# A change to a kernel

A Trainium2 kernel in raw Bass. Each change is traced through the code before it is run; then its result is given, and at the end why.

## The inputs

From the reference program:

~~~python
D_MODEL = 1024
BATCH = 1
SEQ = 512
DEPTH = 1
D_RNN = 1280
N_RNN_BLOCKS = 10
RNN_BLOCK = D_RNN // N_RNN_BLOCKS
RNN_CONV_WIDTH = 4
LRU_C = 8.0
N_HEADS = 8
HEAD_DIM = 128
D_ATTN = N_HEADS * HEAD_DIM
Q_BLOCK = 128
D_FF = 3 * D_MODEL
FFN_CONV_WIDTH = 3
RMS_EPS = 1e-6
SPLIT_SIZES = (D_RNN, D_RNN, D_ATTN, D_ATTN, D_ATTN, N_HEADS, 2 * D_MODEL)
D_IN = sum(SPLIT_SIZES)
N_MOD = 6
kernel_name = "hybrid_rglru_fox_convffn_adaln"
_drawn_inputs = setup_inputs
def setup_inputs(seed: int = 0) -> dict:
    key = jax.random.key(seed)
    ks = iter(jax.random.split(key, 40))
    nrm = lambda shape, s: jax.random.normal(next(ks), shape, jnp.float32) * s
    L = DEPTH
    a0 = jax.random.uniform(next(ks), (L, D_RNN), jnp.float32, 0.9, 0.999)
    return {
        "x": nrm((BATCH, SEQ, D_MODEL), 1.0),
        "c": nrm((BATCH, D_MODEL), 1.0),
        "w_ada": nrm((L, D_MODEL, N_MOD * D_MODEL), D_MODEL ** -0.5),
        "b_ada": nrm((L, N_MOD * D_MODEL), 0.01),
        "g_norm1": 1.0 + nrm((L, D_MODEL), 0.02),
        "w_in": nrm((L, D_MODEL, D_IN), D_MODEL ** -0.5),
        "w_rnn_conv": nrm((L, RNN_CONV_WIDTH, D_RNN), RNN_CONV_WIDTH ** -0.5),
        "b_rnn_conv": nrm((L, D_RNN), 0.01),
        "w_lru_a": nrm((L, N_RNN_BLOCKS, RNN_BLOCK, RNN_BLOCK), RNN_BLOCK ** -0.5),
        "b_lru_a": nrm((L, D_RNN), 0.01),
        "w_lru_i": nrm((L, N_RNN_BLOCKS, RNN_BLOCK, RNN_BLOCK), RNN_BLOCK ** -0.5),
        "b_lru_i": nrm((L, D_RNN), 0.01),
        "lru_lambda": jnp.log(a0) - jnp.log1p(-a0),
        "b_fgate": 3.0 + nrm((L, N_HEADS), 0.1),
        "w_proj_rnn": nrm((L, D_RNN, D_MODEL), D_RNN ** -0.5),
        "w_proj_attn": nrm((L, D_ATTN, D_MODEL), D_ATTN ** -0.5),
        "w_out": nrm((L, D_MODEL, D_MODEL), D_MODEL ** -0.5),
        "g_norm2": 1.0 + nrm((L, D_MODEL), 0.02),
        "w_ffn_up": nrm((L, D_MODEL, 2 * D_FF), D_MODEL ** -0.5),
        "w_ffn_conv": nrm((L, FFN_CONV_WIDTH, D_FF), FFN_CONV_WIDTH ** -0.5),
        "b_ffn_conv": nrm((L, D_FF), 0.01),
        "w_ffn_down": nrm((L, D_FF, D_MODEL), D_FF ** -0.5),
        "w_ada_final": nrm((D_MODEL, 2 * D_MODEL), D_MODEL ** -0.5),
        "b_ada_final": nrm((2 * D_MODEL,), 0.01),
        "g_final": 1.0 + nrm((D_MODEL,), 0.02),
    }
def setup_inputs(seed=0):
    import zlib
    import numpy as np
    out = dict(_drawn_inputs(seed))
    spreads = {}
    factors = {'b_ada': 3.691,
     'g_norm1': 5.088,
     'b_rnn_conv': 8.0,
     'b_lru_a': 35.389,
     'b_lru_i': 31.582,
     'b_fgate': 64.0,
     'g_norm2': 4.952,
     'b_ffn_conv': 37.322,
     'b_ada_final': 5.46,
     'g_final': 9.714}
    for name, (base, spread) in spreads.items():
        noise = np.random.default_rng([zlib.crc32(name.encode()), seed]).standard_normal(out[name].shape)
        drawn = base * np.exp(spread * noise) if base else spread * noise
        out[name] = __import__('jax').numpy.asarray(drawn.astype(out[name].dtype))
    for name, factor in factors.items():
        out[name] = (out[name] * factor).astype(out[name].dtype)
    return out
~~~

## The kernel

This version passes the check below. Parts that the changes do not touch are left out, as marked.

~~~python
import concourse.bass as bass
from concourse import mybir
from contextlib import ExitStack
FP32 = mybir.dt.float32
F32R = mybir.dt.float32r
BF16 = mybir.dt.bfloat16
ACT = mybir.ActivationFunctionType
ALU = mybir.AluOpType
AX_X = mybir.AxisListType.X
ds = bass.ds
P = 128
T = 512
NB = T // P
D = 1024
KD = D // P
DR = 1280
NR = DR // P
H = 8
DFF = 3 * D
NF = DFF // P
EPS = 1e-6
LRU_C = 8.0
MASKED = -1e30
RING = 2
ARENA_KB = 206
COL_XR, COL_GR = 0, DR
COL_Q = 2 * DR
COL_K, COL_V = COL_Q + D, COL_Q + 2 * D
COL_FL = COL_Q + 3 * D
COL_MR = COL_FL + H
COL_MA = COL_MR + D
C_RNN = 0
C_MIX = C_RNN + NR
C_ATT = C_MIX + 2 * KD
C_PRA = C_ATT + 4 * H // 2
C_OUT = C_PRA + KD // 2
C_UP = C_OUT + KD // 2
C_DOWN = C_UP + NF
C_END = C_DOWN + NF // 2
V_BADA = 0
V_G1 = V_BADA + 5 * KD
V_CW = V_G1 + KD
V_ROWS_A = V_CW + 4 * NR
V_CB = V_ROWS_A
V_BA, V_BI, V_LAM = V_CB + NR, V_CB + 2 * NR, V_CB + 3 * NR
V_G2 = V_LAM + NR
V_ROWS_B = V_G2 + KD
V_FW = V_ROWS_B
V_FB = V_FW + 3 * NF
V_END = V_FB + NF
M_SH1, M_SC1, M_GT1, M_SH2, M_SC2 = (KD * v for v in range(5))
N_COLS, N_START = 10, 4
def hybrid_block(nc, x, c, w_ada, b_ada, g_norm1, w_in, w_rnn_conv, b_rnn_conv, w_lru_a, b_lru_a,
# ... lines 54 to 57 left out
    with ctx:
        def sem(name):
            return ctx.enter_context(nc.semaphore(name))
        KB = 1024
        base = -(-nc.sbuf_base // 32) * 32
        ctx.enter_context(nc.sbuf_tensor("arena", [P, ARENA_KB * KB // 4], FP32))
        def at(name, kb, shape, dtype=FP32):
            return nc.alloc_sbuf_tensor_at(name, shape, dtype, offset=base + int(kb * KB))
        HI, LO = 0, 1
        h = at("h", 0, [P, 2, KD, T], F32R)
        wsplit = at("wsplit", 32, [P, RING, 2, 2048], F32R)
        wraw = at("wraw", 64, [P, RING, 2048])
# ... lines 70 to 130 left out
        def cols(a, n):
            return small[:, a:a + n]
# ... lines 133 to 138 left out
        lam_a, lam_e, lam_t, lam_u, lam_p = (cols(56 + NR * j, NR) for j in range(5))
        sp_m8, sp_m16, sp_p8 = (cols(106 + NR * j, NR) for j in range(3))
# ... lines 141 to 144 left out
        ps = ctx.enter_context(nc.psum_tensor("ps", [P, 8, T], FP32))
        xT_dram = nc.dram_tensor("xT_dram", [P, KD, T], FP32).ap()
        nF_dram = nc.dram_tensor("nF_dram", [H, T], FP32).ap()
        w_in_v = w_in[0].rearrange("(k p) n -> p k n", p=P)
# ... lines 149 to 173 left out
        w_hi = sem("w_hi")
        w_lo = sem("w_lo")
# ... lines 176 to 183 left out
        lam_step = sem("lam_step")
        lam_exp = sem("lam_exp")
# ... lines 186 to 192 left out
        xT_copied = sem("xT_copied")
# ... lines 194 to 197 left out
        ada_part = sem("ada_part")
# ... lines 199 to 210 left out
        exp_done = sem("exp_done")
# ... lines 212 to 276 left out
        def landed(c0, i=0, stride=2):
            return 16 * (c0 // 2 + 1) + 8 * stride * i
        def whole(c0, i=0, stride=2):
            return c0 + RING + 1 + stride * i
        def first(c0, i=0, stride=2):
            return c0 + 1 - (2 * KD if c0 >= C_ATT - 4 else 0) + stride * i
        def wait_from(eng, s, value):
            if not isinstance(value, int) or value > 0:
                eng.wait_ge(s, value)
        S_AT = [(2, 0), (4, 0), (2, P), (3, 0)]
        S_ORDER = (0, 2, 3, 1)
        S_READY = (2, 2, 3, 4)
        P_AT = [0, P, 3 * P, 6 * P]
        PT_EVAC = [(5, 0, 4 * P, 0), (6, 0, 4 * P, 4 * P), (4, 2 * P, 2 * P, 8 * P)]
        PT_AT = {0: (5, 0, 0), 1: (6, 0, 4 * P), 3: (6, 3 * P, 7 * P), 2: (4, 2 * P, 8 * P)}
        SCALE = float(P) ** -0.5
        block = ctx.enter_context(nc.Block())
        @block.sync
        def _(sp):
            def load(c0, i, src, k, n, stride=2):
                s = c0 % 2
                sp.wait_ge(w_lo, c0 + 1 + stride * i)
                sp.dma_start(wraw[:, s, 0:k * n].rearrange("p (k n) -> p k n", k=k), src)\
                  .then_inc(w_loaded[s], 16)
            def load_ada(idx, src):
                for s in range(2):
                    sp.wait_ge(ada_part, 8 * idx + 4 * s - 20)
                    sp.dma_start(ada_raw[:, s], src[:, 4 * s:4 * s + 4, :]).then_inc(ada_loaded[s], 16)
            def cols_of(v, col, n):
                return v[:, :, ds(col, n)]
            def load_first(n):
                if n >= 6:
                    sp.wait_ge(ada_mm, 1)
                sp.dma_start(ada_first[:, n % 6],
                             cols_of(w_ada_v, T * (n // 2), T)[:, 4 * (n % 2):4 * (n % 2) + 4, :])\
                  .then_inc(ada_first_loaded[n], 16)
            sp.dma_start(ccol, c[0].rearrange("(k p) -> p k", p=P), allow_slow_non_contiguous=True)\
              .then_inc(c_loaded, 16)
            load_first(0)
            load_first(1)
            for b in range(NB):
                sp.dma_start(x_nat[:, b], x_v[:, b]).then_inc(x_loaded[b], 16)
            for n in range(2, 6):
                load_first(n)
            load(C_RNN, 0, cols_of(w_in_v, COL_XR, 256), KD, 256)
            load_first(6)
            load_first(7)
            load(C_RNN + 1, 0, cols_of(w_in_v, COL_GR, 256), KD, 256)
            def load_lru(blocks):
                sp.dma_start(lru_raw[:, 0], w_la_v[:, blocks, :]).then_inc(lru_loaded, 16)
                sp.dma_start(lru_raw[:, 1], w_li_v[:, blocks, :]).then_inc(lru_loaded, 16)
            sp.wait_ge(ada_mm, 2)
            load_lru(ds(0, 2))
            with sp.Fori(1, NR // 2) as i:
                load(C_RNN, i, cols_of(w_in_v, COL_XR + 256 * i, 256), KD, 256)
                load(C_RNN + 1, i, cols_of(w_in_v, COL_GR + 256 * i, 256), KD, 256)
                sp.wait_ge(lru_lo, 1 + i)
# ... lines 334 to 342 left out
            def load_nF(i4):
                row = nF_dram.rearrange("(a h) t -> a (h t)", a=1)[:, ds(i4 * (T // 2), 2 * T)]
                sp.dma_start(nFb[:, :, :].rearrange("p h t -> p (h t)"), row.broadcast_to([P, 2 * T]))\
                  .then_inc(nF_loaded, 16)
# ... lines 347 to 369 left out
            def load_up(i):
                load(C_UP, i, cols_of(w_up_v, 256 * i, 256), KD, 256)
                load(C_UP + 1, i, cols_of(w_up_v, DFF + 256 * i, 256), KD, 256)
# ... lines 373 to 395 left out
        def _(pool):
            pool.memset(ident[:, :], 0.0).then_inc(consts, 1)
            pool.memset(maskb[:, :], 0.0).then_inc(consts, 1)
            pool.wait_ge(consts, 2)
            pool.affine_select(out=ident[:, :], in_=ident[:, :], compare_op=ALU.not_equal, fill=1.0,
                               base=0, pattern=[[-1, P]], channel_multiplier=1).then_inc(consts, 1)
            pool.affine_select(out=maskb[:, :], in_=maskb[:, :], compare_op=ALU.is_ge, fill=MASKED,
                               base=0, pattern=[[-1, P]], channel_multiplier=1).then_inc(consts, 1)
            pool.wait_ge(consts, 4)
            pool.tensor_copy(identb[:, :], ident[:, :]).then_inc(consts, 1)
            pool.memset(ones[:, :], 1.0).then_inc(consts, 1)
            pool.memset(onesrow[:, :], 1.0).then_inc(consts, 1)
            with pool.Fori(0, NR // 2) as i:
                for t in range(2):
                    pool.wait_ge(sig_done, 4 * i + t + 1)
                    pool.wait_ge(conv_tap, 6 * i + 3 * t + 3)
                    pool.tensor_tensor(ig[:, t], ig[:, t], xc[:, t], ALU.mult).then_inc(ix_done, 1)
                for t in range(2):
                    pool.wait_ge(gelu_done, 2 * i + t + 1)
                    pool.wait_ge(scan_done, 2 * i + t + 1)
                    pool.tensor_tensor(gl[:, t], gl[:, t], th[:, t], ALU.mult).then_inc(y_done, 1)
            for n in range(2 * NB - 1):
                b, cs = n // 2, slice(T * (n % 2), T * (n % 2) + T)
                pool.wait_ge(o_mul, n + 1)
                pool.tensor_tensor(o_nat[:, b, cs], o_nat[:, b, cs], bc[:, 1, cs], ALU.add).then_inc(o_add, 1)
        @block.scalar
        def _(ae):
            def hi(c0, i=0, n=2048, stride=2):
                s = c0 % 2
                ae.wait_ge(w_loaded[s], landed(c0, i, stride))
                ae.wait_ge(w_used, c0 + 1 + stride * i)
                ae.activation(wsplit[:, s, HI, 0:n], wraw[:, s, 0:n], ACT.Copy).then_inc(w_hi, 1)
            def rows(a, r0, src, n):
                ae.dma_start(vrows[r0:r0 + n, a], src).then_inc(vec_loaded, 16)
            def as_rows(v):
                return v.rearrange("(r p) -> r p", p=P)
# ... lines 432 to 442 left out
            rows(2, V_FB - V_ROWS_B, as_rows(b_ffn_conv[0]), NF)
            ae.dma_start(fw[:, :, :], w_in_v[:, :, COL_FL:COL_FL + H]).then_inc(small_loaded, 16)
            ae.dma_start(bfg[:, :], b_fgate[0].rearrange("(h a) -> h a", a=1)).then_inc(small_loaded, 16)
            for b in range(NB):
# ... lines 447 to 449 left out
            for k in range(KD):
                ae.wait_ge(xT_mm, k + 1)
                ae.activation(xT_out[:, k], ps[:, 2 + k % 4, :], ACT.Copy).then_inc(xT_copied, 1)
            ae.wait_ge(xT_copied, KD)
            ae.dma_start(xT_dram, xT_out[:, :, :]).then_inc(xT_stored, 16)
            ae.wait_ge(ms1_mean, 1)
            ae.activation(rs1, ss1, ACT.Sqrt).then_inc(ms1_sqrt, 1)
            ae.wait_ge(lam_step, 1)
            ae.activation(lam_e, lam_a, ACT.Exp).then_inc(lam_exp, 1)
            ae.wait_ge(small_loaded, 32)
            ae.activation(fws[:, HI].rearrange("p k h -> p (k h)"),
# ... lines 461 to 467 left out
            def conv_first(i, t):
                wait_from(ae, xr_part, 4 * i + 2 * t - 2)
                wait_from(ae, ix_done, 2 * i + t - 1)
                if t == 0:
                    ae.wait_ge(tile0, first(C_RNN, i))
                else:
                    ae.wait_ge(w_used, whole(C_RNN, i))
                ae.activation(xc[:, t], ps[:, t, :], ACT.Identity,
                              scale=vec[:, ds(V_CW + 3 * NR + t + 2 * i, 1)],
                              bias=vec[:, ds(V_CB + t + 2 * i, 1)]).then_inc(conv0, 1)
            def lru_high(i):
                ae.wait_ge(lru_loaded, 32 + 32 * i)
                wait_from(ae, gate_mm, 4 * i)
                ae.activation(lru_w[:, HI].rearrange("p a n d -> p (a n d)"),
                              lru_raw[:, :].rearrange("p a n d -> p (a n d)"), ACT.Copy)\
                  .then_inc(lru_hi, 1)
            def gates_first(i):
                wait_from(ae, y_part, 4 * i)
                for t in range(2):
                    if t == 0:
                        ae.wait_ge(tile0, first(C_RNN + 1, i))
                    else:
                        ae.wait_ge(w_used, whole(C_RNN + 1, i))
                    ae.activation(gl[:, t], ps[:, 2 + t, :], ACT.Gelu_apprx_tanh).then_inc(gelu_done, 1)
                ae.wait_ge(gate_mm, 4 * i + 4)
# ... lines 493 to 498 left out
            def gates_exp(i, pair=(0, 1)):
                for t in pair:
                    ae.wait_ge(sig_done, 4 * i + 3 + t)
                    for dst, col, fn in ((av, sp_m8, ACT.Exp), (ev, sp_m16, ACT.Exp), (th, sp_p8, ACT.Tanh)):
                        ae.activation(dst[:, t], rg[:, t], fn, scale=col[:, ds(2 * i + t, 1)])\
                          .then_inc(exp_done, 1)
            def gates_sqrt(i):
                for t in range(2):
                    ae.wait_ge(q_done, 2 * i + t + 1)
                    ae.activation(ev[:, t], ev[:, t], ACT.Sqrt).then_inc(sqrt_done, 1)
            def rnn_step(i, inner=True):
                if inner:
                    hi(C_RNN + 1, i)
                    gates_first(i - 1)
                conv_first(i, 0)
                if inner:
                    gates_exp(i - 1)
                conv_first(i, 1)
                hi(C_RNN + 2, i)
                lru_high(i)
                if inner:
                    gates_sqrt(i - 1)
            rnn_step(0, inner=False)
            with ae.Fori(1, NR // 2) as i:
                rnn_step(i)
            def branch_gate(j, c0, i=0):
                ae.wait_ge(w_used, whole(c0, i))
                ae.activation(merged_a[:, j], ps[:, 0 if c0 != C_MIX + 1 else 1, :], ACT.Sigmoid)\
                  .then_inc(sigr_done, 1)
            i = NR // 2 - 1
            hi(C_MIX + 1, 0, KD * P)
            gates_first(i)
            gates_exp(i, (0,))
# ... lines 532 to 547 left out
            def qk_hi(i, t, which):
                c0 = C_ATT + which
                if t == 0:
                    ae.wait_ge(tile0, first(c0, i, 4))
                else:
                    ae.wait_ge(w_used, whole(c0, i, 4))
                ae.activation(qk[:, t, which, HI], ps[:, t, :], ACT.Copy,
                              scale=SCALE if which == 0 else 1.0).then_inc(att_hi, 1)
            def v_hi(i, half):
                if half == 0:
                    ae.wait_ge(tile0, first(C_ATT + 2, i, 4))
                else:
                    ae.wait_ge(w_used, whole(C_ATT + 2, i, 4))
                ae.activation(vh[:, HI, 2 * half:2 * half + 2].rearrange("p b d -> p (b d)"),
                              ps[:, half, :], ACT.Copy).then_inc(att_hi, 1)
            def gate_a(i, t):
                if t == 0:
                    ae.wait_ge(tile0, first(C_ATT - 1, i, 4))
                else:
                    ae.wait_ge(w_used, whole(C_ATT - 1, i, 4))
                ae.activation(sig_a[:, 2 * (i - 1) + t], ps[:, t, :], ACT.Sigmoid).then_inc(siga_done, 1)
            def exps(i, t):
                for turn, qb in enumerate(S_ORDER):
                    pr = prob[:, t, P_AT[qb]:P_AT[qb] + P * (qb + 1)]
                    ae.wait_ge(s_max, 8 * (i - 1) + 4 * t + turn + 1)
                    ae.activation(pr, pr, ACT.Exp, bias=nmx[:, t, qb:qb + 1],
                                  accum_out=psum_row[:, t, qb:qb + 1]).then_inc(p_exp, 1)
            def probs_hi(i, t):
                for g, (bank, a, n, to) in enumerate(PT_EVAC):
                    ae.wait_ge(t_mm, 6 * (i - 1) + 3 * t + g + 1)
                    ae.activation(pt[:, HI, to:to + n], ps[:, bank, a:a + n], ACT.Copy).then_inc(pt_hi, 1)
            def y_hi(i, t):
                ae.wait_ge(pv_mm, 2 * (i - 1) + t + 1)
                ae.activation(yatt[:, HI, 2 * (i - 1) + t], ps[:, 7, :], ACT.Copy).then_inc(ya_hi, 1)
            def att_step(i):
                hi(C_ATT, i, stride=4)
# ... lines 584 to 629 left out
            def x1_rows(half):
                for b in range(NB):
                    ae.wait_ge(x1n_mm, 4 * half + b + 1)
                    ae.activation(x1_nat[:, b, T * half:T * half + T], ps[:, 4 + b, :], ACT.Copy)\
                      .then_inc(x1n_done, 1)
# ... lines 635 to 657 left out
            def down_hi(c0, i=0):
                hi(c0, i)
                for u in range(2):
                    n = 2 * (c0 - C_DOWN) + u
                    ae.wait_ge(act_done, n + 1 + 4 * i)
                    ae.activation(act_s[:, 2 * (c0 % 2) + u, HI], act[:, n + 4 * i], ACT.Copy)\
                      .then_inc(act_hi, 1)
# ... lines 665 to 698 left out
        def _(ve):
            F = FP32
            def lo(c0, i=0, n=2048, stride=2):
                s = c0 % 2
                ve.wait_ge(w_hi, c0 + 1 + stride * i)
                ve.tensor_tensor(wsplit[:, s, LO, 0:n], wraw[:, s, 0:n],
                                 wsplit[:, s, HI, 0:n].bitcast(F), ALU.subtract).then_inc(w_lo, 1)
            def ada(idx):
                first_ones = isinstance(idx, int) and idx < N_START
                if not (first_ones and idx == 2):
                    ve.wait_ge(ada_mm, idx)
                for k in range(KD):
                    if first_ones:
                        if k % 4 == 0:
                            ve.wait_ge(ada_first_loaded[2 * idx + k // 4], 16)
                        w = ada_first[:, (2 * idx + k // 4) % 6, k % 4]
                    else:
                        if k % 4 == 0:
                            ve.wait_ge(ada_loaded[k // 4], 16 * (idx - N_START) + 16)
                        w = ada_raw[:, k // 4, k % 4]
                    if k == 0:
                        ve.tensor_scalar(ada_acc[:, :], w, cact[:, 0:1], None, ALU.mult)\
                          .then_inc(ada_part, 1)
                    else:
                        ve.wait_ge(ada_part, 8 * (idx - 2) + k)
                        ve.scalar_tensor_tensor(ada_acc[:, :], w, cact[:, k:k + 1], ada_acc[:, :],
                                                ALU.mult, ALU.add).then_inc(ada_part, 1)
            def ada_store(idx, bank=6):
                ve.wait_ge(ada_mm, idx + 1)
                ve.tensor_tensor(ada_diag[:, :].rearrange("p (j n) -> p j n", j=4),
                                 ps[:, bank, :].rearrange("p (j n) -> p j n", j=4),
                                 ident[:, :].rearrange("p (a n) -> p a n", a=1).broadcast_to([P, 4, P]),
                                 ALU.mult).then_inc(ada_pick, 1)
                ve.wait_ge(ada_pick, idx + 1)
                m = mod[:, ds(4 * idx, 4)]
                ve.tensor_reduce(m, ada_diag[:, :].rearrange("p (j n) -> p j n", j=4), AX_X, ALU.add)\
                  .then_inc(ada_sum, 1)
                ve.wait_ge(ada_sum, idx + 1)
                ve.tensor_tensor(m, m, vec[:, ds(V_BADA + 4 * idx, 4)], ALU.add).then_inc(ada_out, 1)
            def ada_store_row(idx):
                ve.wait_ge(ada_mm, idx + 1)
                row = bc[:, :, :].rearrange("p v d -> p (v d)")[:, ds(T * idx - T * N_COLS, T)]
                ve.tensor_tensor(row, ps[:, 6, :], row, ALU.add).then_inc(ada_out, 1)
# ... lines 742 to 749 left out
                  .then_inc(cact_row, 1)
            ve.wait_ge(ms1_sum, NB)
            ve.tensor_scalar(ss1, ss1, 1.0 / D, EPS, ALU.mult, ALU.add).then_inc(ms1_mean, 1)
            ve.wait_ge(ms1_sqrt, 1)
            ve.reciprocal(rs1, rs1).then_inc(rs1_done, 1)
            ve.wait_ge(rs1_done, 1)
            for b in range(NB):
                ve.tensor_scalar(diag1[:, P * b:P * b + P], ident[:, :], rs1[:, b:b + 1], None, ALU.mult)\
                  .then_inc(diag1_done, 1)
            ve.wait_ge(vec_mm, 1)
            ve.tensor_copy(vec[:, :], ps[:, 0, 0:V_END]).then_inc(vec_ok, 1)
            ve.wait_ge(vec_ok, 1)
            lam = vec[:, V_LAM:V_LAM + NR]
            ve.scalar_tensor_tensor(lam_a, lam, -1.0, lam, ALU.mult, ALU.min).then_inc(lam_step, 1)
            ada_store(0)
            ada(2)
            n = 1
            def lam_do(ins):
                nonlocal n
                ins.then_inc(lam_step, 1)
                n += 1
                ve.wait_ge(lam_step, n)
            ve.wait_ge(lam_exp, 1)
            lam_do(ve.tensor_scalar(lam_t, lam_e, 2.0, None, ALU.add))
            lam_do(ve.reciprocal(lam_t, lam_t))
            lam_do(ve.tensor_tensor(lam_t, lam_t, lam_e, ALU.mult))
            lam_do(ve.tensor_tensor(lam_u, lam_t, lam_t, ALU.mult))
            lam_do(ve.tensor_scalar(lam_p, lam_u, 2.0 / 17, 2.0 / 15, ALU.mult, ALU.add))
            for d in (13, 11, 9, 7, 5, 3, 1):
                lam_do(ve.tensor_tensor(lam_p, lam_p, lam_u, ALU.mult))
                lam_do(ve.tensor_scalar(lam_p, lam_p, 2.0 / d, None, ALU.add))
            lam_do(ve.tensor_tensor(lam_p, lam_p, lam_t, ALU.mult))
            lam_do(ve.tensor_scalar(lam_u, lam, -1.0, 0.0, ALU.mult, ALU.max))
            lam_do(ve.tensor_tensor(lam_p, lam_p, lam_u, ALU.add))
            lam_do(ve.tensor_scalar(sp_m8, lam_p, -LRU_C, None, ALU.mult))
            lam_do(ve.tensor_scalar(sp_m16, lam_p, -2 * LRU_C, None, ALU.mult))
            lam_do(ve.tensor_scalar(sp_p8, lam_p, LRU_C, None, ALU.mult))
            ada_store(1, 1)
            ada_store(2)
            ve.wait_ge(fw_hi, 1)
            ve.tensor_tensor(fws[:, LO].rearrange("p k h -> p (k h)"), fw[:, :, :].rearrange("p k h -> p (k h)"),
                             fws[:, HI].rearrange("p k h -> p (k h)").bitcast(F), ALU.subtract).then_inc(fw_lo, 1)
            lo(C_RNN)
            ada(3)
            lo(C_RNN + 1)
            ada_store(3, 1)
            ve.wait_ge(ada_out, 4)
            ve.scalar_tensor_tensor(gs1, mod[:, M_SC1:M_SC1 + KD], 1.0, vec[:, V_G1:V_G1 + KD],
                                    ALU.add, ALU.mult).then_inc(gs_done, 1)
            ve.wait_ge(gs_done, 1)
            ve.wait_ge(rs1_mm, 1)
            ve.wait_ge(xT_copied, KD)
            def h_low(k):
                ve.wait_ge(h_hi, k + 1)
                ve.scalar_tensor_tensor(h[:, LO, k], htmp[:, k % 2], mod[:, M_SH1 + k:M_SH1 + k + 1],
                                        h[:, HI, k].bitcast(F), ALU.add, ALU.subtract).then_inc(h_lo, 1)
            for k in range(KD):
                wait_from(ve, h_lo, k - 1)
# ... lines 808 to 812 left out
            def conv(i, t):
                ve.wait_ge(conv0, 2 * i + t + 1)
                for d in range(1, 4):
                    if d > 1:
                        ve.wait_ge(conv_tap, 6 * i + 3 * t + d - 1)
                    ve.scalar_tensor_tensor(xc[:, t, d:T], ps[:, t, 0:T - d],
                                            vec[:, ds(V_CW + (3 - d) * NR + t + 2 * i, 1)], xc[:, t, d:T],
                                            ALU.mult, ALU.add).then_inc(conv_tap, 1)
            def xr_split(i, t):
                wait_from(ve, gate_mm, 4 * i)
                ve.wait_ge(conv_tap, 6 * i + 3 * t + 3)
                ve.tensor_copy(xrs[:, t, HI], xc[:, t]).then_inc(xr_part, 1)
                ve.wait_ge(xr_part, 4 * i + 2 * t + 1)
                ve.tensor_tensor(xrs[:, t, LO], xc[:, t], xrs[:, t, HI].bitcast(F), ALU.subtract)\
                  .then_inc(xr_part, 1)
            def lru_low(i):
                ve.wait_ge(lru_hi, 1 + i)
                ve.tensor_tensor(lru_w[:, LO].rearrange("p a n d -> p (a n d)"),
                                 lru_raw[:, :].rearrange("p a n d -> p (a n d)"),
                                 lru_w[:, HI].rearrange("p a n d -> p (a n d)").bitcast(F), ALU.subtract)\
                  .then_inc(lru_lo, 1)
            def decay(i, t):
                ve.wait_ge(exp_done, 6 * i + 3 * t + 3)
                ve.scalar_tensor_tensor(ev[:, t], ev[:, t], 1.0, th[:, t], ALU.add, ALU.mult)\
                  .then_inc(q_done, 1)
            def recur(i, t):
                ve.wait_ge(sqrt_done, 2 * i + t + 1)
                ve.wait_ge(ix_done, 2 * i + t + 1)
                ve.tensor_tensor(ig[:, t], ev[:, t], ig[:, t], ALU.mult).then_inc(u_done, 1)
                ve.wait_ge(u_done, 2 * i + t + 1)
                ve.tensor_tensor_scan(th[:, t], av[:, t], ig[:, t], 0.0, ALU.mult, ALU.add)\
                  .then_inc(scan_done, 1)
            def y_split(i, t):
                ve.wait_ge(y_done, 2 * i + t + 1)
                ve.tensor_copy(yrnn[:, HI, 2 * i + t], gl[:, t]).then_inc(y_part, 1)
                ve.wait_ge(y_part, 4 * i + 2 * t + 1)
                ve.tensor_tensor(yrnn[:, LO, 2 * i + t], gl[:, t], yrnn[:, HI, 2 * i + t].bitcast(F),
                                 ALU.subtract).then_inc(y_part, 1)
            def rnn_step(i, inner=True):
                if inner:
                    lo(C_RNN + 1, i)
                conv(i, 0)
                xr_split(i, 0)
                if inner:
                    decay(i - 1, 0)
                    decay(i - 1, 1)
                conv(i, 1)
                xr_split(i, 1)
                lo(C_RNN + 2, i)
                lru_low(i)
                if inner:
                    recur(i - 1, 0)
                    recur(i - 1, 1)
                    y_split(i - 1, 0)
                    y_split(i - 1, 1)
            rnn_step(0, inner=False)
            ve.wait_ge(xT_stored, 16)
            ve.wait_ge(h_tmp, KD)
            with ve.Fori(1, NR // 2) as i:
                rnn_step(i)
            def gate_product(j, c0, i=0):
                ve.wait_ge(sigr_done, j + 1)
                ve.wait_ge(w_used, whole(c0, i))
                ve.tensor_tensor(merged_a[:, j], ps[:, 2 if c0 != C_MIX + 15 else 3, :], merged_a[:, j], ALU.mult)\
                  .then_inc(mixa_done, 1)
            i = NR // 2 - 1
# ... lines 879 to 888 left out
            ve.wait_ge(consts, 7)
            ve.tensor_scalar(fl1[:, :], ps[0:H, 3, :], bfg[:, 0:1], None, ALU.add).then_inc(fl_step, 1)
            ve.wait_ge(fl_step, 1)
            ve.scalar_tensor_tensor(fl2[:, :], fl1[:, :], -1.0, fl1[:, :], ALU.mult, ALU.min).then_inc(fl_step, 1)
            ve.wait_ge(fl_act, 1)
            ve.tensor_scalar(fl2[:, :], fl2[:, :], 1.0, None, ALU.add).then_inc(fl_step, 1)
            ve.tensor_scalar(fl1[:, :], fl1[:, :], 0.0, None, ALU.min).then_inc(fl_step, 1)
            ve.wait_ge(fl_act, 2)
            ve.wait_ge(fl_step, 4)
            ve.tensor_tensor(fl1[:, :], fl2[:, :], fl1[:, :], ALU.subtract).then_inc(fl_step, 1)
            ve.wait_ge(fl_step, 5)
            ve.tensor_tensor_scan(nF[:, :], onesrow[:, :], fl1[:, :], 0.0, ALU.mult, ALU.add)\
# ... lines 901 to 914 left out
            def qk_lo(i, t, which):
                n0 = 1 + 2 * which + t
                ve.wait_ge(att_hi, n0 + 6 * i)
                ve.scalar_tensor_tensor(qk[:, t, which, LO], ps[:, t, :], SCALE if which == 0 else 1.0,
                                        qk[:, t, which, HI].bitcast(F), ALU.mult, ALU.subtract)\
                  .then_inc(att_lo, 1)
            def v_lo(i, half):
                ve.wait_ge(att_hi, 5 + half + 6 * i)
                sl = slice(2 * half, 2 * half + 2)
                ve.tensor_tensor(vh[:, LO, sl].rearrange("p b d -> p (b d)"), ps[:, half, :],
                                 vh[:, HI, sl].rearrange("p b d -> p (b d)").bitcast(F), ALU.subtract)\
                  .then_inc(att_lo, 1)
            def scores_add(i, t):
                if t == 0:
                    ve.wait_ge(nF_loaded, 16 * i)
                for turn, qb in enumerate(S_ORDER):
                    n = P * (qb + 1)
                    bank, a = S_AT[qb]
                    pr = prob[:, t, P_AT[qb]:P_AT[qb] + n]
                    ve.wait_ge(s_mm, 8 * (i - 1) + 4 * t + S_READY[turn])
                    ve.scalar_tensor_tensor(pr, ps[:, bank, a:a + n], nFq[:, qb, ds(2 * (i - 1) + t, 1)],
                                            nFb[:, t, 0:n], ALU.subtract, ALU.add).then_inc(s_add, 1)
                    ve.wait_ge(s_add, 8 * (i - 1) + 4 * t + turn + 1)
                    ve.tensor_reduce(nmx[:, t, qb:qb + 1], pr, AX_X, ALU.max, negate=True).then_inc(s_max, 1)
            def probs_norm(i, t):
                ve.wait_ge(p_exp, 8 * (i - 1) + 4 * t + 4)
                ve.reciprocal(rsum[:, t], psum_row[:, t]).then_inc(p_rec, 1)
                ve.wait_ge(p_rec, 2 * (i - 1) + t + 1)
                for qb in range(NB):
                    pr = prob[:, t, P_AT[qb]:P_AT[qb] + P * (qb + 1)]
                    ve.tensor_scalar(pr, pr, rsum[:, t, qb:qb + 1], None, ALU.mult).then_inc(p_norm, 1)
            def probs_lo(i, t):
                for g, (bank, a, n, to) in enumerate(PT_EVAC):
                    ve.wait_ge(pt_hi, 6 * (i - 1) + 3 * t + g + 1)
                    ve.tensor_tensor(pt[:, LO, to:to + n], ps[:, bank, a:a + n],
                                     pt[:, HI, to:to + n].bitcast(F), ALU.subtract).then_inc(pt_lo, 1)
            def y_lo(i, t):
                ve.wait_ge(ya_hi, 2 * (i - 1) + t + 1)
                ve.tensor_tensor(yatt[:, LO, 2 * (i - 1) + t], ps[:, 7, :],
                                 yatt[:, HI, 2 * (i - 1) + t].bitcast(F), ALU.subtract).then_inc(ya_lo, 1)
# ... lines 955 to 1049 left out
            def h2_low(k):
                ve.wait_ge(h2_hi, k + 1)
                ve.scalar_tensor_tensor(h[:, LO, k], htmp2[:, k % 2], mod[:, M_SH2 + k:M_SH2 + k + 1],
                                        h[:, HI, k].bitcast(F), ALU.add, ALU.subtract).then_inc(h2_lo, 1)
# ... lines 1054 to 1060 left out
            def down_lo(c0, i=0):
                lo(c0, i)
                for u in range(2):
                    n = 2 * (c0 - C_DOWN) + u
                    sl = 2 * (c0 % 2) + u
                    ve.wait_ge(act_hi, n + 1 + 4 * i)
                    ve.tensor_tensor(act_s[:, sl, LO], act[:, n + 4 * i], act_s[:, sl, HI].bitcast(F),
                                     ALU.subtract).then_inc(act_lo, 1)
# ... lines 1069 to 1105 left out
            def gate_y(b):
                for half in range(2):
                    n, cs = 2 * b + half, slice(T * half, T * half + T)
                    ve.wait_ge(down_mm, n + 1)
                    ve.tensor_tensor(x2[:, b, cs], ps[:, n, :], bc[:, 0, cs], ALU.mult).then_inc(x2_mul, 1)
                for half in range(2):
                    n, cs = 2 * b + half, slice(T * half, T * half + T)
                    ve.wait_ge(x2_mul, n + 1)
                    ve.tensor_tensor(x2[:, b, cs], x2[:, b, cs], x1_nat[:, b, cs], ALU.add).then_inc(x2_add, 1)
            ve.wait_ge(bc_done, 1)
            gate_y(0)
            for b in range(NB):
# ... lines 1118 to 1125 left out
                ve.wait_ge(ms3_sqrt, b + 1)
                ve.reciprocal(rs3[:, b:b + 1], rs3[:, b:b + 1]).then_inc(rs3_done, 1)
                ve.wait_ge(rs3_done, b + 1)
                for half in range(2):
# ... lines 1130 to 1136 left out
        def _(te):
            def mm3(dst, lhs, rhs, start, stop):
                te.matmul(dst, lhs(LO), rhs(HI), start=start, stop=False)
                te.matmul(dst, lhs(HI), rhs(LO), start=False, stop=False)
                return te.matmul(dst, lhs(HI), rhs(HI), start=False, stop=stop)
            def w_tile(s, k, t, n):
                return lambda part: wsplit[:, s, part, k * n + P * t:k * n + P * t + P]
            def features(x_, k):
                return lambda part: x_[:, part, k]
            def project(c0, x_, bank, t, n=256, kk=KD, ready=None):
                for k in range(kk):
                    if ready:
                        ready(k)
                    ins = mm3(ps[:, bank, :], w_tile(c0 % 2, k, t, n), features(x_, k), k == 0, k == kk - 1)
                return ins
            def project2(c0, x_, bank, ready):
                for k in range(KD):
                    ready(k)
                    for t in range(2):
                        ins = mm3(ps[:, bank + t, :], w_tile(c0 % 2, k, t, 256), features(x_, k),
                                  k == 0, k == KD - 1)
                        if k == KD - 1:
                            ins.then_inc(tile0 if t == 0 else w_used, 1)
            def ada_total(idx, bank=6, free=0):
                te.wait_ge(ada_part, 8 * (idx - 2) + 8)
                te.wait_ge(ada_out, idx - free)
                te.matmul(ps[:, bank, :], ones[:, :], ada_acc[:, :], start=True, stop=True).then_inc(ada_mm, 1)
            def ada_whole(idx, bank):
                for k in range(KD):
                    if k % 4 == 0:
                        te.wait_ge(ada_first_loaded[2 * idx + k // 4], 16)
                    ins = te.matmul(ps[:, bank, :], cact_rows[:, k], ada_first[:, 2 * idx + k // 4, k % 4],
                                    start=k == 0, stop=k == KD - 1)
                ins.then_inc(ada_mm, 1)
            te.sem_inc(w_used, RING)
            te.wait_ge(cact_row, KD)
# ... lines 1173 to 1175 left out
            for k in range(KD):
                if k >= 4:
                    te.wait_ge(xT_copied, k - 3)
                for b in range(NB):
                    ins = te.transpose(ps[:, 2 + k % 4, P * b:P * b + P], x_nat[:, b, P * k:P * k + P],
                                       ident[:, :])
                ins.then_inc(xT_mm, 1)
            te.wait_ge(diag1_done, NB)
            te.matmul(ps[:, 7, :], ones[:, :], diag1[:, :], start=True, stop=True).then_inc(rs1_mm, 1)
            te.wait_ge(vec_loaded, 16 * 10)
            te.transpose(ps[:, 0, 0:V_ROWS_A], vrows[0:V_ROWS_A, 0], ident[0:V_ROWS_A, 0:V_ROWS_A])
            nb_, nc_ = V_ROWS_B - V_ROWS_A, V_END - V_ROWS_B
            te.transpose(ps[:, 0, V_ROWS_A:V_ROWS_B], vrows[0:nb_, 1], ident[0:nb_, 0:nb_])
            te.transpose(ps[:, 0, V_ROWS_B:V_END], vrows[0:nc_, 2], ident[0:nc_, 0:nc_]).then_inc(vec_mm, 1)
            ada_whole(1, 1)
            ada_total(2, 6, 1)
            ada_total(3, 1, 1)
            def rnn_gates(i):
                te.wait_ge(lru_lo, 2 + i)
                wait_from(te, sig_done, 4 * i)
                for t in range(2):
                    te.wait_ge(xr_part, 4 * i + 2 * t + 2)
                    for g in range(2):
                        mm3(ps[:, 4 + 2 * g + t, :], lambda part: lru_w[:, part, g, t],
                            lambda part: xrs[:, t, part], True, True).then_inc(gate_mm, 1)
            def rnn_step(i, peeled=False):
                te.wait_ge(w_lo, whole(C_RNN, i))
                if peeled:
                    project2(C_RNN, h, 0, lambda k: te.wait_ge(h_lo, k + 1))
                else:
                    te.wait_ge(conv_tap, 6 * i)
                    project(C_RNN, h, 0, 0).then_inc(tile0, 1)
                    project(C_RNN, h, 1, 1).then_inc(w_used, 1)
                te.wait_ge(w_lo, whole(C_RNN + 1, i))
                wait_from(te, gelu_done, 2 * i)
                project(C_RNN + 1, h, 2, 0).then_inc(tile0, 1)
                project(C_RNN + 1, h, 3, 1).then_inc(w_used, 1)
                rnn_gates(i)
            rnn_step(0, peeled=True)
            with te.Fori(1, NR // 2) as i:
                rnn_step(i)
            def gate_mr(c0, bank, i=0):
                te.wait_ge(w_lo, whole(c0, i))
                project(c0, h, bank, 0, P).then_inc(w_used, 1)
            def proj_rnn(c0, bank, i=0, y_ready=None):
                te.wait_ge(w_lo, whole(c0, i))
                project(c0, yrnn, bank, 0, P, NR, y_ready).then_inc(w_used, 1)
            te.wait_ge(conv_tap, 3 * NR)
# ... lines 1224 to 1227 left out
            for k in range(KD):
                ins = mm3(ps[0:H, 3, :], lambda part: fws[:, part, k], features(h, k), k == 0, k == KD - 1)
            ins.then_inc(fl_mm, 1)
            proj_rnn(C_MIX + 2, 2, 0, lambda k: te.wait_ge(y_part, 2 * k + 2))
            te.wait_ge(sigr_done, 2)
# ... lines 1233 to 1244 left out
            for b in range(NB):
                ins = te.transpose(ps[:, 1, H * b:H * b + H], nF[:, P * b:P * b + P], ident[0:H, 0:H])
            ins.then_inc(nFq_mm, 1)
            def qk_proj(i, which, t):
                c0 = C_ATT + which
                if t == 0:
                    te.wait_ge(w_lo, whole(c0, i, 4))
                project(c0, h, t, t).then_inc(tile0 if t == 0 else w_used, 1)
            def v_proj(i):
                te.wait_ge(w_lo, whole(C_ATT + 2, i, 4))
                s = C_ATT % 2
                for b in range(NB):
# ... lines 1257 to 1265 left out
            def gate_proj(i, t):
                if t == 0:
                    te.wait_ge(w_lo, whole(C_ATT - 1, i, 4))
                te.wait_ge(att_lo, 6 * (i - 1) + 5 + t)
                project(C_ATT - 1, h, t, t).then_inc(tile0 if t == 0 else w_used, 1)
            def scores(i, t):
                te.wait_ge(att_lo, 6 * (i - 1) + 4)
                if t == 1:
                    te.wait_ge(s_add, 8 * (i - 1) + 4)
                for qb in S_ORDER:
                    n = P * (qb + 1)
                    bank, a = S_AT[qb]
                    mm3(ps[:, bank, a:a + n], lambda part: qk[:, t, 0, part, P * qb:P * qb + P],
                        lambda part: qk[:, t, 1, part, 0:n], True, False)
                    te.matmul(ps[:, bank, a + n - P:a + n], identb[:, :], maskb[:, :], start=False, stop=True)\
                      .then_inc(s_mm, 1)
            def prob_transposes(i, t):
                te.wait_ge(p_norm, 8 * (i - 1) + 4 * t + 4)
                for kbs in ((0,), (1, 3), (2,)):
                    if kbs == (2,) and t == 0:
                        te.wait_ge(s_add, 8 * (i - 1) + 8)
                    for kb in kbs:
                        bank, a, _ = PT_AT[kb]
                        for qb in range(kb, NB):
                            at_ = a + P * (qb - kb)
                            pcol = P_AT[qb] + P * kb
                            ins = te.transpose(ps[:, bank, at_:at_ + P], prob[:, t, pcol:pcol + P], ident[:, :])
                    ins.then_inc(t_mm, 1)
            def weighted(i, t):
                te.wait_ge(pt_lo, 6 * (i - 1) + 3 * t + 3)
                if t == 1:
                    te.wait_ge(ya_lo, 2 * (i - 1) + 1)
                for kb in range(NB):
                    n = T - P * kb
                    a = PT_AT[kb][2]
                    ins = mm3(ps[:, 7, P * kb:T], lambda part: vh[:, part, kb, P * t:P * t + P],
                              lambda part: pt[:, part, a:a + n], kb == 0, kb == NB - 1)
                ins.then_inc(pv_mm, 1)
# ... lines 1304 to 1337 left out
            def pra_first(k0, k1, t):
                for k in range(k0, k1):
                    te.wait_ge(ya_lo, k + 1)
                    ins = mm3(ps[:, t, :], w_tile(C_PRA % 2, k, t, 256), features(yatt, k), k == 0, k == KD - 1)
                return ins
# ... lines 1343 to 1364 left out
            def x1_transposes(half, blocks=range(NB)):
                for b in blocks:
                    for j in range(4):
                        ins = te.transpose(ps[:, 4 + b, P * j:P * j + P], x1T[:, 4 * half + j, P * b:P * b + P],
                                           ident[:, :])
                    ins.then_inc(x1n_mm, 1)
# ... lines 1371 to 1395 left out
            def up_step(i, peeled=False):
                te.wait_ge(w_lo, whole(C_UP, i))
                if peeled:
                    project2(C_UP, h, 0, lambda k: te.wait_ge(h2_lo, k + 1))
                else:
                    te.wait_ge(fconv_tap, 4 * i)
                    project(C_UP, h, 0, 0).then_inc(tile0, 1)
                    project(C_UP, h, 1, 1).then_inc(w_used, 1)
                te.wait_ge(w_lo, whole(C_UP + 1, i))
                wait_from(te, act_done, 2 * i)
                project(C_UP + 1, h, 2, 0).then_inc(tile0, 1)
                project(C_UP + 1, h, 3, 1).then_inc(w_used, 1)
# ... lines 1408 to 1414 left out
            def down_half(s, u, b, half, start, stop):
                return mm3(ps[:, 2 * b + half, :], lambda part: act_s[:, 2 * s + u, part, P * b:P * b + P],
                           lambda part: wsplit[:, s, part, D * u + T * half:D * u + T * half + T], start, stop)
            def down_chunk(c0, i=0, start=False):
                te.wait_ge(w_lo, whole(c0, i))
                te.wait_ge(act_lo, 2 * (c0 - C_DOWN) + 2 + 4 * i)
                for u in range(2):
                    for b in (2, 3, 0, 1):
                        if start and u == 0 and b == 2:
                            te.wait_ge(ada_out, 16)
                        if start and u == 0 and b == 0:
                            te.wait_ge(act_done, NF)
                        for half in range(2):
                            ins = down_half(c0 % 2, u, b, half, start and u == 0, False)
                ins.then_inc(w_used, 1)
# ... lines 1430 to 1446 left out
INPUTS = ["x", "c", "w_ada", "b_ada", "g_norm1", "w_in", "w_rnn_conv", "b_rnn_conv", "w_lru_a", "b_lru_a",
          "w_lru_i", "b_lru_i", "lru_lambda", "b_fgate", "w_proj_rnn", "w_proj_attn", "w_out", "g_norm2",
          "w_ffn_up", "w_ffn_conv", "b_ffn_conv", "w_ffn_down", "w_ada_final", "b_ada_final", "g_final"]
def kernel(**inputs):
# ... lines 1451 to 1455 left out
    for name in INPUTS:
        a = np.ascontiguousarray(inputs[name])
        arrays[f"in_{name}"] = a
        args.append(nc.dram_tensor(f"in_{name}", a.shape, mybir.dt.from_np(a.dtype), kind="ExternalInput").ap())
    args.append(nc.dram_tensor("out_x", (1, T, D), FP32, kind="ExternalOutput").ap())
# ... lines 1461 to 1464 left out
~~~

## The check

Each version is built for the chip and then run in the instruction-level simulator with its race detector on. The run must end, and the outputs must be finite and agree with the reference within bounds. A version can fail by a data race, a semaphore race, a deadlock, NaN or inf, wrong values, a read of memory that it has not written, or a refusal by the build. The simulator fills memory that was never written with NaN and refuses most reads of bytes that still belong to an earlier tile.

## Change 1, to the kernel above

~~~diff
--- before.py
+++ after.py
@@ -300,7 +300,7 @@
                   .then_inc(w_loaded[s], 16)
             def load_ada(idx, src):
                 for s in range(2):
-                    sp.wait_ge(ada_part, 8 * idx + 4 * s - 20)
+                    sp.wait_ge(ada_part, 8 * (idx - 4) + 4 * s + 4)
                     sp.dma_start(ada_raw[:, s], src[:, 4 * s:4 * s + 4, :]).then_inc(ada_loaded[s], 16)
             def cols_of(v, col, n):
                 return v[:, :, ds(col, n)]
@@ -318,9 +318,9 @@
                 sp.dma_start(x_nat[:, b], x_v[:, b]).then_inc(x_loaded[b], 16)
             for n in range(2, 6):
                 load_first(n)
-            load(C_RNN, 0, cols_of(w_in_v, COL_XR, 256), KD, 256)
             load_first(6)
             load_first(7)
+            load(C_RNN, 0, cols_of(w_in_v, COL_XR, 256), KD, 256)
             load(C_RNN + 1, 0, cols_of(w_in_v, COL_GR, 256), KD, 256)
             def load_lru(blocks):
                 sp.dma_start(lru_raw[:, 0], w_la_v[:, blocks, :]).then_inc(lru_loaded, 16)
@@ -405,6 +405,10 @@
             pool.tensor_copy(identb[:, :], ident[:, :]).then_inc(consts, 1)
             pool.memset(ones[:, :], 1.0).then_inc(consts, 1)
             pool.memset(onesrow[:, :], 1.0).then_inc(consts, 1)
+            pool.wait_ge(w_hi, C_RNN + 2)
+            pool.wait_ge(w_lo, C_RNN + RING + 1)
+            pool.tensor_tensor(wsplit[:, 1, LO], wraw[:, 1], wsplit[:, 1, HI].bitcast(FP32), ALU.subtract)\
+                .then_inc(w_lo, 1)
             with pool.Fori(0, NR // 2) as i:
                 for t in range(2):
                     pool.wait_ge(sig_done, 4 * i + t + 1)
@@ -705,7 +709,7 @@
                                  wsplit[:, s, HI, 0:n].bitcast(F), ALU.subtract).then_inc(w_lo, 1)
             def ada(idx):
                 first_ones = isinstance(idx, int) and idx < N_START
-                if not (first_ones and idx == 2):
+                if not first_ones:
                     ve.wait_ge(ada_mm, idx)
                 for k in range(KD):
                     if first_ones:
@@ -720,7 +724,7 @@
                         ve.tensor_scalar(ada_acc[:, :], w, cact[:, 0:1], None, ALU.mult)\
                           .then_inc(ada_part, 1)
                     else:
-                        ve.wait_ge(ada_part, 8 * (idx - 2) + k)
+                        ve.wait_ge(ada_part, 8 * (idx - 3) + k)
                         ve.scalar_tensor_tensor(ada_acc[:, :], w, cact[:, k:k + 1], ada_acc[:, :],
                                                 ALU.mult, ALU.add).then_inc(ada_part, 1)
             def ada_store(idx, bank=6):
@@ -762,37 +766,14 @@
             lam = vec[:, V_LAM:V_LAM + NR]
             ve.scalar_tensor_tensor(lam_a, lam, -1.0, lam, ALU.mult, ALU.min).then_inc(lam_step, 1)
             ada_store(0)
-            ada(2)
-            n = 1
-            def lam_do(ins):
-                nonlocal n
-                ins.then_inc(lam_step, 1)
-                n += 1
-                ve.wait_ge(lam_step, n)
-            ve.wait_ge(lam_exp, 1)
-            lam_do(ve.tensor_scalar(lam_t, lam_e, 2.0, None, ALU.add))
-            lam_do(ve.reciprocal(lam_t, lam_t))
-            lam_do(ve.tensor_tensor(lam_t, lam_t, lam_e, ALU.mult))
-            lam_do(ve.tensor_tensor(lam_u, lam_t, lam_t, ALU.mult))
-            lam_do(ve.tensor_scalar(lam_p, lam_u, 2.0 / 17, 2.0 / 15, ALU.mult, ALU.add))
-            for d in (13, 11, 9, 7, 5, 3, 1):
-                lam_do(ve.tensor_tensor(lam_p, lam_p, lam_u, ALU.mult))
-                lam_do(ve.tensor_scalar(lam_p, lam_p, 2.0 / d, None, ALU.add))
-            lam_do(ve.tensor_tensor(lam_p, lam_p, lam_t, ALU.mult))
-            lam_do(ve.tensor_scalar(lam_u, lam, -1.0, 0.0, ALU.mult, ALU.max))
-            lam_do(ve.tensor_tensor(lam_p, lam_p, lam_u, ALU.add))
-            lam_do(ve.tensor_scalar(sp_m8, lam_p, -LRU_C, None, ALU.mult))
-            lam_do(ve.tensor_scalar(sp_m16, lam_p, -2 * LRU_C, None, ALU.mult))
-            lam_do(ve.tensor_scalar(sp_p8, lam_p, LRU_C, None, ALU.mult))
             ada_store(1, 1)
-            ada_store(2)
+            ada(3)
+            ada_store(2, 5)
             ve.wait_ge(fw_hi, 1)
             ve.tensor_tensor(fws[:, LO].rearrange("p k h -> p (k h)"), fw[:, :, :].rearrange("p k h -> p (k h)"),
                              fws[:, HI].rearrange("p k h -> p (k h)").bitcast(F), ALU.subtract).then_inc(fw_lo, 1)
             lo(C_RNN)
-            ada(3)
-            lo(C_RNN + 1)
-            ada_store(3, 1)
+            ada_store(3)
             ve.wait_ge(ada_out, 4)
             ve.scalar_tensor_tensor(gs1, mod[:, M_SC1:M_SC1 + KD], 1.0, vec[:, V_G1:V_G1 + KD],
                                     ALU.add, ALU.mult).then_inc(gs_done, 1)
@@ -865,7 +846,29 @@
                     recur(i - 1, 1)
                     y_split(i - 1, 0)
                     y_split(i - 1, 1)
+            ve.wait_ge(w_lo, RING + 2)
             rnn_step(0, inner=False)
+            n = 1
+            def lam_do(ins):
+                nonlocal n
+                ins.then_inc(lam_step, 1)
+                n += 1
+                ve.wait_ge(lam_step, n)
+            ve.wait_ge(lam_exp, 1)
+            lam_do(ve.tensor_scalar(lam_t, lam_e, 2.0, None, ALU.add))
+            lam_do(ve.reciprocal(lam_t, lam_t))
+            lam_do(ve.tensor_tensor(lam_t, lam_t, lam_e, ALU.mult))
+            lam_do(ve.tensor_tensor(lam_u, lam_t, lam_t, ALU.mult))
+            lam_do(ve.tensor_scalar(lam_p, lam_u, 2.0 / 17, 2.0 / 15, ALU.mult, ALU.add))
+            for d in (13, 11, 9, 7, 5, 3, 1):
+                lam_do(ve.tensor_tensor(lam_p, lam_p, lam_u, ALU.mult))
+                lam_do(ve.tensor_scalar(lam_p, lam_p, 2.0 / d, None, ALU.add))
+            lam_do(ve.tensor_tensor(lam_p, lam_p, lam_t, ALU.mult))
+            lam_do(ve.tensor_scalar(lam_u, lam, -1.0, 0.0, ALU.mult, ALU.max))
+            lam_do(ve.tensor_tensor(lam_p, lam_p, lam_u, ALU.add))
+            lam_do(ve.tensor_scalar(sp_m8, lam_p, -LRU_C, None, ALU.mult))
+            lam_do(ve.tensor_scalar(sp_m16, lam_p, -2 * LRU_C, None, ALU.mult))
+            lam_do(ve.tensor_scalar(sp_p8, lam_p, LRU_C, None, ALU.mult))
             ve.wait_ge(xT_stored, 16)
             ve.wait_ge(h_tmp, KD)
             with ve.Fori(1, NR // 2) as i:
@@ -1158,7 +1161,7 @@
                         if k == KD - 1:
                             ins.then_inc(tile0 if t == 0 else w_used, 1)
             def ada_total(idx, bank=6, free=0):
-                te.wait_ge(ada_part, 8 * (idx - 2) + 8)
+                te.wait_ge(ada_part, 8 * (idx - 3) + 8)
                 te.wait_ge(ada_out, idx - free)
                 te.matmul(ps[:, bank, :], ones[:, :], ada_acc[:, :], start=True, stop=True).then_inc(ada_mm, 1)
             def ada_whole(idx, bank):
@@ -1182,14 +1185,15 @@
                 ins.then_inc(xT_mm, 1)
             te.wait_ge(diag1_done, NB)
             te.matmul(ps[:, 7, :], ones[:, :], diag1[:, :], start=True, stop=True).then_inc(rs1_mm, 1)
+            ada_whole(1, 1)
             te.wait_ge(vec_loaded, 16 * 10)
             te.transpose(ps[:, 0, 0:V_ROWS_A], vrows[0:V_ROWS_A, 0], ident[0:V_ROWS_A, 0:V_ROWS_A])
             nb_, nc_ = V_ROWS_B - V_ROWS_A, V_END - V_ROWS_B
             te.transpose(ps[:, 0, V_ROWS_A:V_ROWS_B], vrows[0:nb_, 1], ident[0:nb_, 0:nb_])
             te.transpose(ps[:, 0, V_ROWS_B:V_END], vrows[0:nc_, 2], ident[0:nc_, 0:nc_]).then_inc(vec_mm, 1)
-            ada_whole(1, 1)
-            ada_total(2, 6, 1)
-            ada_total(3, 1, 1)
+            te.wait_ge(xT_copied, KD)
+            ada_whole(2, 5)
+            ada_total(3, 6, 2)
             def rnn_gates(i):
                 te.wait_ge(lru_lo, 2 + i)
                 wait_from(te, sig_done, 4 * i)
~~~

### Trace

1. The hunks in order.
   - `load_ada`: the `ada_part` threshold changes from `8 * idx + 4 * s - 20` to `8 * (idx - 4) + 4 * s + 4`.
   - SP queue: `load(C_RNN, 0, ...)` moves behind `load_first(6)` and `load_first(7)`.
   - Pool: new waits on `w_hi` and `w_lo`, then a subtraction into `wsplit[:, 1, LO]` that increments `w_lo`.
   - `ada`: the `ada_mm` wait is dropped for every idx below 4; the `ada_part` base goes from idx-2 to idx-3.
   - DVE prologue: `ada(2)` and `lo(C_RNN + 1)` go, the `lam_do` chain leaves, `ada(3)` moves up, and the stores of idx 2 and 3 use banks 5 and 6.
   - DVE: `ve.wait_ge(w_lo, RING + 2)` stands before `rnn_step(0)`, and the `lam_do` chain stands after it.
   - PE: the `ada_total` base changes, `ada_whole(1, 1)` goes before the vec transposes, and `ada_whole(2, 5)` and `ada_total(3, 6, 2)` replace the two totals.

2. `ada_part` counts. The first increments are now those of `ada(3)`, values 1 to 8. At k=1 the wait is 8*0+1 = 1, and at k=7 it is 7. For idx 4, k=0 waits `ada_mm` >= 4 and makes 9; k=1 waits 8+1 = 9. `ada_total(3)` waits 8 and `ada_total(4)` waits 16. `load_ada(4)` waits 4 and 8, the two halves of `ada(3)`. A later idx 9 waits 44 and 48, which are the halves of `ada(8)` (values 41 to 48). The renumbering is consistent.

3. Could `load_ada(4)` overwrite slots 4 and 5 of `ada_first` before `ada_whole(2, 5)` reads them? The buffer addresses are left out. SP has by then passed `load(C_RNN, 1)`, which waits `w_lo` >= 3. That value comes from `lo(C_RNN)`, issued on DVE after `ada_store(2, 5)`, whose wait is `ada_mm` >= 3. The PE reads are therefore finished.

4. `ada_first` slots. idx 3 uses slots 0 and 1, loaded by `load_first(6)` and `load_first(7)` after `ada_mm` >= 1. `ada(3)` waits `ada_first_loaded[6]` and `[7]`. `ada_whole(2)` waits items 4 and 5. The later place of `load(C_RNN, 0)` depends only on `ada_whole(0)`, which needs none of its bytes. The first `load_lru` still waits `ada_mm` >= 2, which now comes before the `vrows` transposes; whether those buffers share bytes is left out and stays unused here.

5. PSUM.
   - Bank 5: the transposes for k=3 and 7 were evacuated before `te.wait_ge(xT_copied, KD)` passes. `ada_store(2, 5)` reads after `ada_mm` >= 3. The next printed writer is `rnn_gates(0)` at t=1, g=0, behind `xr_part` >= 4, incremented by DVE after the store, and the store's product was awaited through `ada_pick`.
   - Bank 6: `ada_total(3, 6, 2)` waits `ada_out` >= 1, after `ada_store(0)` has read the bank. `rnn_gates(0)` writes it only behind `xr_part`, after `ada_store(3)`.
   - Bank 1: `ada_whole(1, 1)` still follows the `diag1_done` wait, and `project2` writes bank 1 only after `h_lo` >= 1, which follows `ada_store(1, 1)` on DVE.

6. Pool subtraction. `hi(C_RNN)` and `hi(C_RNN + 1)` bring `w_hi` to 2. `lo(C_RNN)` brings `w_lo` from 2 to 3. Pool waits for both and makes 4. DVE waits 4 before it can issue `lo(C_RNN + 2)`, so the increments from two engines stay ordered. PE waits `whole(1)` = 4 before chunk 1. SP reloads raw slot 1 only at `w_lo` >= 4. The operands are SBUF with 2048 columns each; the Trainium skill bars GpSimd from PSUM only. Does any cycle arise? Pool's earlier work, the seven `consts` increments, precedes the wait; `hi(C_RNN + 1)` needs the DMA and `w_used` >= 2, supplied by `te.sem_inc(w_used, RING)`. No cycle closes.

7. `ada_acc`. `ada(3)` is its first writer, so the dropped `ada_mm` wait leaves no older matmul reading it. The next writer, idx 4, waits `ada_mm` >= 4, after `ada_total(3)`.

8. The lambda chain. The last three operations write `sp_m8`, `sp_m16` and `sp_p8` on DVE. They are read on ScalarE by `gates_exp`, with `scale=col[:, ds(2 * i + t, 1)]`. The printed wait there is `ae.wait_ge(sig_done, 4 * i + 3 + t)`, for i=0 the values 3 and 4. Does that wait imply that the chain is done?

9. Before the change it did. DVE finished the chain, with `ve.wait_ge(lam_step, n)` after each operation, and only then reached `xr_split(0, ...)`. That split feeds `xr_part`, then `gate_mm`, then the sigmoids.
   After the change, DVE does `conv(0,0)`, `xr_split(0,0)`, `conv(0,1)`, `xr_split(0,1)`, `lo(C_RNN + 2, 0)` and `lru_low(0)`, and only afterwards the chain. `rnn_gates(0)` needs `lru_lo` >= 2 and `xr_part` 2 and 4, all incremented ahead of the chain.

10. Could another ScalarE wait on the way order it? In the Fori trip i=1 the order is:
    - `hi(C_RNN + 1, 1)`: `w_loaded[1]` >= 32, whose load waits `w_lo` >= 4 (the Pool increment), and `w_used` >= 4, from chunks 0 and 1 on PE.
    - `gates_first(0)`: `y_part` >= 0 is skipped; `tile0` and `w_used` come from chunk 1; `gate_mm` >= 4. Six lines of its tail are left out and are not guessed at.
    - `conv_first(1, 0)`: `xr_part` >= 2, `ix_done` >= 1, `tile0` >= 3. The PE tile needs `w_lo` >= 5, from `lo(C_RNN + 2, 0)`, and `conv_tap` >= 6, both before the chain.
    - `gates_exp(0)`: `sig_done` only.
    Pool's `ix_done` needs `sig_done` and `conv_tap` 3, again before the chain. The printed `lam_step` wait on ScalarE is for 1, the very first step. No printed wait connects the final `lam_do` increments with the read of `sp_m8`.

11. The opposite direction adds no order either: DVE reaches `decay(0, 0)` only after the chain, but that follows the ScalarE read through `exp_done`. DVE's roughly 25 small operations merely happen alongside the PE projection. The Trainium skill's overview page says engines run independently unless a semaphore stands between them, so relative speed is no ordering. An early read would also see unwritten columns, yet the conflict already exists as a pair of unordered accesses.

12. Weighing. The renumbered counts, the moved banks and the Pool split close on their waits. What remains is DVE writing `sp_m8`, `sp_m16` and `sp_p8` while ScalarE reads them in `gates_exp(0)`, unordered on every schedule by the printed lines. The only doubt is the omitted tail of `gates_first`. The forecast is a data race on those SBUF columns, with no deadlock or semaphore fault ahead of it.

Verdict before the run: it fails with a data race (chance of passing: 12 in 100).

### Result

The version failed with a data race.

~~~text
RaceCondition: Single-core race (core 0)
READ(small_112) without proper synchronization with prior op WRITE(small_112) which is DVE instruction #91, but this READ is only synchronized with DVE instructions through #68.
Prior Instruction I-1537 : DVE TensorScalarPtr wait:S[lam_step]>=23 out=[dt.float32@small_112_set+106:[[160, 128], [1, 10]]] in=[dt.float32@small_112_set+96:[[160, 128], [1, 10]], -8] op0=AluOpType.mult reverse0=False op1=AluOpType.bypass reverse1=False apply_transpose=False is_tensor_scalar_addr=False is_scalar_tensor_tensor=False is_tensor_tensor_scan=False negate_second_output=False  update:S[lam_step]++1
Current Instruction I-687 : ACT Activation out=[dt.float32@av_63_set:[[1024, 128], [1, 512]]] in=[dt.float32@rg_61_set:[[1024, 128], [1, 512]], 0, dt.float32@small_112_set:R[Activation_tmp_685][[160, 128], [1, 1]], 0] func=ActivationFunctionType.Exp  update:S[exp_done]++1
~~~

## Trying a fix

Steps 8 to 12 of the trace found this. DVE instruction #91 writes `sp_m8`, columns 106 to 115 of `small`, after `lam_step` >= 23; ACT I-687, the first `Exp` of `gates_exp(0)`, is ordered only through DVE #68. ScalarE must wait for the chain's final `lam_step`, 1 + 25 = 26.

~~~diff
--- before.py
+++ after.py
@@ -524,4 +524,5 @@
                     gates_sqrt(i - 1)
             rnn_step(0, inner=False)
+            ae.wait_ge(lam_step, 26)
             with ae.Fori(1, NR // 2) as i:
                 rnn_step(i)
~~~

The count 26 covers `sp_m8`, `sp_m16` and `sp_p8`, and one wait before the loop serves every later `gates_exp`. No cycle appears: the chain needs `lam_exp`, and DVE reaches it with the `hi(C_RNN + 2, 0)` and `lru_high(0)` results that ScalarE issues before this wait. The remaining risk is a second fault in left-out lines, such as another user of the lambda columns or an overlap of `lru_raw` with `vrows`; a pass is the likelier outcome. Chance of passing: 87 in 100.

The patched version passed the check.

The run confirms that one wait for the 26th `lam_step` increment, which is the chain's last, closes the race; the patched version was not run on a chip. The patch cures the fault. It gives up the overlap of the chain with `hi(C_RNN + 1, 1)` and `gates_first(0)` on ScalarE. The same wait directly before `gates_exp(i - 1)` in `rnn_step` would keep it. The hunks passed together; none was tested alone.

## Why change 1 failed

In the original kernel the whole chain preceded `xr_split(0, ...)` on DVE, so the path through `xr_part`, `gate_mm` and `sig_done` covered the scale columns.

The deciding rule, that engines order each other only through semaphores, is in the Trainium skill's overview. A chip has no order there either and could scale by stale columns; whether its timing would expose that is not run.

The trace in hindsight. The forecast was right, by the right cause. Steps 8 to 10 decided it.

Step 10 is false in "`y_part` >= 0 is skipped": inside `Fori` the value is not a Python int, so `wait_from` issues the wait, which passes at 0.

Step 3 rested on the left-out call sites of `load_ada`. Step 9 took `lru_lo` >= 2 to be met by `lru_low(0)`, though the initial increment is not printed.

The message settles the doubt about the tail of `gates_first`: it holds no wait that covers the write. The Pool subtraction, the renumbered `ada_part` counts and the banks remain in the patched version, which passed.

To carry over. When a block whose results another engine reads is moved later on its engine, check that each such reader is ordered, directly or through other engines, after the last write of what it reads. The old order may have come only through increments that followed the block on the same engine.
